# A change to a kernel

A Trainium2 kernel in Tile. Each change is traced through the code before it is run; then its result is given, and at the end why.

## The inputs

From the reference program:

~~~python
D_MODEL = 1024
BATCH = 1
SEQ = 512
DEPTH = 2
GRID_W = 64
CTX_LEN = 256
HEAD_DIM = 64
NA_HEADS = 8
NA_WIN_H = 8
NA_WIN_W = 16
GQA_Q_HEADS = 8
GQA_KV_HEADS = 2
GQA_REP = GQA_Q_HEADS // GQA_KV_HEADS
NA_WIDTH = NA_HEADS * HEAD_DIM
GQA_Q_WIDTH = GQA_Q_HEADS * HEAD_DIM
GQA_KV_WIDTH = GQA_KV_HEADS * HEAD_DIM
IN_SIZES = (NA_WIDTH, NA_WIDTH, NA_WIDTH, GQA_Q_WIDTH, GQA_KV_WIDTH, GQA_KV_WIDTH, D_MODEL, D_MODEL)
IN_COLS = sum(IN_SIZES)
IN_SPLITS = tuple(int(v) for v in np.cumsum(IN_SIZES)[:-1])
D_FF = -(-(8 * D_MODEL) // (3 * 256)) * 256
Q_BLOCK = 128
ROPE_THETA = 10000.0
EPS = 1e-6
SCALE = HEAD_DIM ** -0.5
kernel_name = "hybrid_natten_gqa_prefix_dit"
_drawn_inputs = setup_inputs
def setup_inputs(seed: int = 0) -> dict:
    key = jax.random.key(seed)
    ks = jax.random.split(key, 18)
    f32 = jnp.float32
    nrm = lambda k, shp, sc: jax.random.normal(k, shp, f32) * sc
    return {
        "x": nrm(ks[0], (BATCH, SEQ, D_MODEL), 1.0),
        "c": nrm(ks[1], (BATCH, D_MODEL), 1.0),
        "ctx": nrm(ks[2], (BATCH, CTX_LEN, D_MODEL), 1.0),
        "c_ctx": nrm(ks[3], (D_MODEL,), 1.0),
        "w_mod": nrm(ks[4], (DEPTH, D_MODEL, 6 * D_MODEL), D_MODEL ** -0.5),
        "b_mod": nrm(ks[5], (DEPTH, 6 * D_MODEL), 0.01),
        "norm1": 1.0 + nrm(ks[6], (DEPTH, D_MODEL), 0.02),
        "w_in": nrm(ks[7], (DEPTH, D_MODEL, IN_COLS), D_MODEL ** -0.5),
        "na_rpb": nrm(ks[8], (DEPTH, NA_HEADS, 2 * NA_WIN_H - 1, 2 * NA_WIN_W - 1), 0.1),
        "q_gain": 1.0 + nrm(ks[9], (DEPTH, HEAD_DIM), 0.02),
        "k_gain": 1.0 + nrm(ks[10], (DEPTH, HEAD_DIM), 0.02),
        "w_pa": nrm(ks[11], (DEPTH, NA_WIDTH, D_MODEL), NA_WIDTH ** -0.5),
        "w_pb": nrm(ks[12], (DEPTH, GQA_Q_WIDTH, D_MODEL), GQA_Q_WIDTH ** -0.5),
        "w_o": nrm(ks[13], (DEPTH, D_MODEL, D_MODEL), D_MODEL ** -0.5),
        "norm2": 1.0 + nrm(ks[14], (DEPTH, D_MODEL), 0.02),
        "w_ffn_in": nrm(ks[15], (DEPTH, D_MODEL, 2 * D_FF), D_MODEL ** -0.5),
        "w_ffn_out": nrm(ks[16], (DEPTH, D_FF, D_MODEL), D_FF ** -0.5),
        "final_norm": 1.0 + nrm(ks[17], (D_MODEL,), 0.02),
    }
def setup_inputs(seed=0):
    import zlib
    import numpy as np
    out = dict(_drawn_inputs(seed))
    spreads = {}
    factors = {'b_mod': 2.969,
     'norm1': 8.0,
     'na_rpb': 8.0,
     'q_gain': 8.0,
     'k_gain': 8.0,
     'norm2': 2.89,
     'final_norm': 2.86}
    for name, (base, spread) in spreads.items():
        noise = np.random.default_rng([zlib.crc32(name.encode()), seed]).standard_normal(out[name].shape)
        drawn = base * np.exp(spread * noise) if base else spread * noise
        out[name] = __import__('jax').numpy.asarray(drawn.astype(out[name].dtype))
    for name, factor in factors.items():
        out[name] = (out[name] * factor).astype(out[name].dtype)
    return out
~~~

## The kernel

This version passes the check below. Parts that the changes do not touch are left out, as marked.

~~~python
# ... lines 1 to 3 stand in the diff
import concourse.tile as tile
from concourse import mybir
from concourse.bass_utils import run_bass_kernel_spmd
F32 = mybir.dt.float32
F32R = mybir.dt.float32r
AF = mybir.ActivationFunctionType
ALU = mybir.AluOpType
AX = mybir.AxisListType
PSUM = bass.MemoryType.PSUM
DRAM = bass.MemoryType.DRAM
P = 128
D = 1024
KB = D // P
S = 512
CTX = 256
T = S + CTX
DEPTH = 2
HD = 64
# ... lines 22 to 28 left out
BIG = 3.0e38
COLS = dict(nq=(0, 4), nk=(512, 4), gq=(1536, 4), gk=(2048, 1), gv=(2176, 1), ga=(2304, 8), gb=(3328, 8))
ORDER = ("gk", "gv", "gq", "nk", "nq", "ga", "gb")
BLOCK = {}
for _n in ORDER:
# ... lines 34 to 39 stand in the diff
        self.uid = 0
    def name(self, s):
        self.uid += 1
        return f"{s}{self.uid}"
    def slot(self, n, dt=F32, cols=T):
        return self.spool.tile([P, cols], dt, tag="s", name=self.name(n))
    def ps(self, tag, n="ps", cols=512):
        return self.psum.tile([P, cols], F32, tag=tag, bufs=self.pbufs[tag], name=self.name(n))
    def weight(self, src, cols):
        nc = self.nc
        raw = self.wpool.tile([P, cols], F32, tag="wr", name=self.name("wr"))
        nc.sync.dma_start(raw, src)
        hi = self.wpool.tile([P, cols], F32R, tag="wh", name=self.name("wh"))
        nc.scalar.activation(hi, raw, AF.Copy)
# ... lines 54 to 60 stand in the diff
        for k in range(nk):
            c = slice(k * P, (k + 1) * P)
            for i, (u, v) in enumerate(((whi, rhi), (whi, rlo), (wlo, rhi))):
                nc.tensor.matmul(
# ... lines 65 to 70 stand in the diff
        nc.scalar.activation(hi[:, :n], src, AF.Copy)
        nc.gpsimd.tensor_tensor(lo[:, :n], src, hi[:, :n].bitcast(F32), op=ALU.subtract)
        return hi, lo
    def constants(self, pool):
# ... lines 75 to 79 left out
        self.ccol = load("ccol", [P, KB * 2])
        self.ident = load("ident", [P, P])
        self.bmod = load("bmod", [P, DEPTH, 48])
        self.norms = load("norms", [P, 2 * DEPTH + 1, KB])
# ... lines 84 to 95 left out
        nc.vector.tensor_scalar(self.qgain, self.gain[:, 0:DEPTH], QSCALE, None, op0=ALU.mult)
        self.mod = [pool.tile([P, 2, 48], F32, name=f"mod{l}") for l in range(DEPTH)]
        self.A = [[pool.tile([P, 2, KB], F32, name=f"A{l}_{i}") for i in range(2)] for l in range(DEPTH)]
# ... lines 99 to 134 stand in the diff
            nc.vector.tensor_tensor_reduce(
                w, w, crow[:, 0], 1.0, 0.0, ALU.mult, ALU.add, self.mod[l][:, 0, n : n + 1])
    def mod_bias(self, l, lo, up):
# ... lines 138 to 159 left out
        sq = pool.tile([P, S], F32, tag="sq", name=self.name("sq"))
# ... lines 161 to 177 left out
    def modulated(self, l, i, x, acc, a, b, h, pool):
# ... lines 179 to 181 left out
        for k in range(KB):
# ... lines 183 to 191 left out
            nc.vector.scalar_tensor_tensor(
                lo[:, a:b], u, sh, hi[:, a:b].bitcast(F32), op0=ALU.add, op1=ALU.subtract)
    def project(self, l, what, j, h, spans, tag="g"):
        w = self.weight(self.d["win"][l, BLOCK[what, j]], D)
# ... lines 196 to 202 stand in the diff
        nc = self.nc
        sh = pool.tile([P, S], F32, tag="qt", name=self.name("sh"))
        nc.vector.stream_shuffle(sh, t[:, :S], [i ^ 1 for i in range(32)])
# ... lines 206 to 218 stand in the diff
        r = pool.tile([P, 16], F32, tag="hr", name=self.name("hr"))
        nc.vector.tensor_scalar(r[:, : 2 * nb], st[:, : 2 * nb], EPS, None, op0=ALU.add)
        nc.gpsimd.tensor_tensor(r[:, : 2 * nb], r[:, : 2 * nb], self.expo[:, : 2 * nb], op=ALU.pow)
# ... lines 222 to 232 stand in the diff
        for a, b in spans:
            rb = self.ps("g", "rb")
# ... lines 235 to 238 left out
        hi = pool.tile([P, T], F32R, tag="qt", name=self.name("khi"))
        lo = pool.tile([P, T], F32R, tag="qt", name=self.name("klo"))
# ... lines 241 to 243 left out
        for v in range(2):
# ... lines 245 to 250 left out
            out.append(two)
        return out
# ... lines 253 to 261 stand in the diff
            src = tp[:, : b - a].rearrange("p (t v c) -> p v t c", v=2, c=HD)
            for v in range(2):
                o = out[v][:].rearrange("p (t x c) -> p x t c", x=2, c=HD)[:, :, a // P : b // P]
# ... lines 265 to 282 stand in the diff
            row = slice(v * HD, (v + 1) * HD)
# ... lines 284 to 318 stand in the diff
                nc.scalar.activation(o[:, 0], src, AF.Copy)
                nc.vector.tensor_tensor(o[:, 1], src, o[:, 0].bitcast(F32), op=ALU.subtract)
    def na_q(self, l, j, h, spans, qs):
        nc = self.nc
# ... lines 323 to 329 stand in the diff
                row = slice(v * HD, (v + 1) * HD)
                for f, u, o in moves:
                    to = slice(o, o + u - f)
                    nc.scalar.activation(hi[row, to], ps[row, f:u], AF.Copy, scale=QSCALE)
                    nc.vector.scalar_tensor_tensor(
                        lo[row, to], ps[row, f:u], QSCALE, hi[row, to].bitcast(F32), op0=ALU.mult, op1=ALU.subtract)
        for v in range(2):
            row, oth = slice(v * HD, (v + 1) * HD), slice((1 - v) * HD, (2 - v) * HD)
            for t in qs[2 * j + v]:
                nc.sync.dma_start(t[oth, :n].bitcast(F32), t[row, :n].bitcast(F32))
    def soften(self, p, s, pool):
# ... lines 341 to 347 stand in the diff
        lo = pool.tile([P, 512], F32R, tag="pt", name=self.name("ptl"))
        nc.scalar.activation(hi, tp, AF.Copy)
        nc.vector.tensor_tensor(lo, tp, hi[:].bitcast(F32), op=ALU.subtract)
        return hi, lo
    def join(self, y, out, head, moves, pool):
        nc = self.nc
        ys = pool.tile([P, 256], F32, tag="ys", bufs=2, name=self.name("ys"))
        nc.scalar.activation(ys[0:HD], y[HD:P, 0:256], AF.Copy)
# ... lines 356 to 366 stand in the diff
                    nc.tensor.matmul(s[:, lo:up], qt[:, b * P : (b + 1) * P], k[:, lo:up], start=first, stop=not first)
            m = pool.tile([P, 2], F32, tag="m", bufs=4, name=self.name("m"))
            nc.vector.tensor_reduce(m[:, 0:1], s[:, :T], axis=AX.X, op=ALU.min)
            c = 2 * b + v
            nc.vector.tensor_tensor(m[:, 0:1], m[:, 0:1], r[:, c : c + 1], op=ALU.mult)
            p = pool.tile([P, T], F32, tag="p", name=self.name("p"))
# ... lines 373 to 446 stand in the diff
            else:
                parts = [(0, P, P * b), (P, 256, 0)]
# ... lines 449 to 456 left out
            kind = (0, 1, 1, 2)[b]
            nc.vector.tensor_tensor_reduce(
                z, s[:, 0:512], bias[kind], 1.0, BIG, ALU.add, ALU.min, m[:, 0:1])
# ... lines 460 to 467 stand in the diff
                    to = 2 * j + b if c else 2 * b + j
# ... lines 469 to 520 stand in the diff
        ):
            pool_ = _Bufs(pool, dict(z=4, pt=8))
            masks = pool.tile([P, 3, 256], F32, name=self.name("masks"))
            nc.sync.dma_start(masks, d["masks"])
            sets = []
            for a in range(2):
                ts = [pool.tile([P, 512], F32, name=self.name(f"bm{a}_{k}_")) for k in range(3)]
# ... lines 528 to 561 stand in the diff
                hi, lo = self.halves(t[:, :n], n)
                yh[0].append(hi)
                yh[1].append(lo)
            for j in range(KB):
# ... lines 566 to 572 stand in the diff
                else:
                    hi, lo = self.slot("mh", F32R), self.slot("ml", F32R)
# ... lines 575 to 639 left out
    def run(self):
        nc, tc, d = self.nc, self.tc, self.d
        joint = [(0, S), (S, T)]
        with (
# ... lines 644 to 650 stand in the diff
            self.pbufs = dict(a=8)
            h = ([], [])
            with (
# ... lines 654 to 677 stand in the diff
                    tc.tile_pool(name=f"m{l}", bufs=1, reuse_waits="tile") as pool_,
# ... lines 679 to 696 stand in the diff
                        nc.sync.dma_start(x[k][:, :n], d["x"][k] if l == 0 else xd[k])
                    h2 = self.out_proj(l, merged, x, groups, pool)
# ... lines 699 to 721 left out
class _Bufs:
    def __init__(self, pool, bufs):
        self.pool, self.bufs = pool, bufs
    def tile(self, shape, dt, tag=None, bufs=None, name=None):
        return self.pool.tile(shape, dt, tag=tag, bufs=bufs or self.bufs[tag], name=name)
# ... lines 727 to 732 left out
    half = HD // 2
# ... lines 734 to 739 left out
    masks = np.full((P, 3, 256), BIG, f)
    for kind, b in enumerate((0, 1, 3)):
# ... lines 742 to 745 left out
    return dict(cos=cos, sin=sin, masks=masks, ident=np.eye(P, dtype=f))
def _layout(a):
# ... lines 748 to 751 left out
    def blocks(m):
        k, n = m.shape
        return m.reshape(k // P, P, n // P, P).transpose(2, 1, 0, 3).reshape(n // P, P, k)
    win = []
    for l in range(DEPTH):
        parts = [blocks(w[l][:, COLS[n][0] : COLS[n][0] + P * COLS[n][1]]) for n in ORDER]
        v = w[l][:, 1024:1536].reshape(2, 4, P, 2, 256).transpose(3, 0, 2, 1, 4).reshape(4, P, D)
# ... lines 759 to 765 stand in the diff
    two = lambda g: np.concatenate([g, g], axis=-1)
    d = dict(
        x=x.T.reshape(KB, P, T),
        ccol=np.stack([a["c"][0], a["c_ctx"]]).reshape(2, KB, P).transpose(2, 1, 0).reshape(P, KB * 2),
        crow=np.stack([a["c"][0], a["c_ctx"]]),
        bmod=a["b_mod"].reshape(DEPTH, 48, P).transpose(2, 0, 1),
# ... lines 772 to 778 stand in the diff
        wo=np.stack([blocks(a["w_o"][l]) for l in range(DEPTH)]),
        wfi=np.stack([blocks(fi[l]) for l in range(DEPTH)]),
        wfo=np.stack([blocks(a["w_ffn_out"][l]) for l in range(DEPTH)]),
        rpb=a["na_rpb"][:, :, dr, dc],
# ... lines 783 to 788 left out
    dram = {k: nc.dram_tensor(k, v.shape, mybir.dt.from_np(v.dtype), kind="ExternalInput").ap() for k, v in arrays.items()}
# ... lines 790 to 797 left out
~~~

## The check

Each version is built for the chip and then run in the instruction-level simulator with its race detector on. The run must end, and the outputs must be finite and agree with the reference within bounds. A version can fail by a data race, a semaphore race, a deadlock, NaN or inf, wrong values, a read of memory that it has not written, or a refusal by the build. The simulator fills memory that was never written with NaN and refuses most reads of bytes that still belong to an earlier tile. Tile gives a tile its slot at its first write; tiles of one tag take their slots in the order in which the code first writes them, while other ready work may be reordered; a deadlock over slots is found when the kernel is built.

## Change 1, to the kernel above

~~~diff
--- before.py
+++ after.py
@@ -1,3 +1,4 @@
+from collections import deque
 import numpy as np
 import concourse.bass as bass
 import concourse.bacc as bacc
@@ -34,6 +35,66 @@
     for _j in range(COLS[_n][1]):
         BLOCK[_n, _j] = len(BLOCK)
 NV0 = len(BLOCK)
+COL = 0.216 / 512
+PASS = 0.109
+def drain(steps):
+    while True:
+        try:
+            next(steps)
+        except StopIteration as e:
+            return e.value
+class Flow:
+    def __init__(self, fillers):
+        self.clock = 0.0
+        self.fillers = [[steps, 0.0, may] for steps, _, may in fillers]
+        self.total = sum(cost for _, cost, _ in fillers) or 1.0
+        self.spent = 0.0
+    def until(self, latency):
+        return Until(self.clock + latency)
+    def fill(self):
+        for f in self.fillers[:2]:
+            steps, wake, may = f
+            if wake > self.clock or not may():
+                continue
+            try:
+                v = next(steps)
+            except StopIteration:
+                self.fillers.remove(f)
+                return True
+            if isinstance(v, Until):
+                f[1] = v.t
+            else:
+                self.clock += v
+                self.spent += v
+            return True
+        return False
+    def run(self, steps, total):
+        mine = 0.0
+        for v in steps:
+            if isinstance(v, Until):
+                while self.clock < v.t and self.fill():
+                    pass
+                self.clock = max(self.clock, v.t)
+            else:
+                self.clock += v
+                mine += v
+                while self.spent / self.total < mine / total and self.fill():
+                    pass
+        while self.fillers:
+            if not self.fill():
+                self.clock += 0.5
+    def force(self, ready):
+        while not ready():
+            if not self.fill():
+                self.clock += 0.5
+class Until:
+    def __init__(self, t):
+        self.t = t
+class Item:
+    def __init__(self, scores, turns, values, free, ready, cost, done=None):
+        self.scores, self.turns, self.values, self.done = scores, turns, values, done
+        self.free, self.ready, self.cost = free, ready, cost
+        self.at = 0.0
 class Trunk:
     def __init__(self, tc, nc, dram):
         self.tc, self.nc, self.d = tc, nc, dram
@@ -54,7 +115,7 @@
         lo = self.wpool.tile([P, cols], F32R, tag="wl", name=self.name("wl"))
         nc.gpsimd.tensor_tensor(lo, raw, hi[:].bitcast(F32), op=ALU.subtract)
         return hi, lo
-    def gemm(self, ps, w, rhs, a, b, nk=KB):
+    def steps(self, ps, w, rhs, a, b, nk=KB):
         nc = self.nc
         whi, wlo = w
         rhi, rlo = rhs
@@ -65,6 +126,9 @@
                     ps[:, : b - a], u[:, c], v[k][:, a:b],
                     start=(k == 0 and i == 0), stop=(k == nk - 1 and i == 2),
                 )
+            yield 3 * (b - a) * COL
+    def gemm(self, *args):
+        drain(self.steps(*args))
     def halves(self, src, n, tag="s"):
         nc = self.nc
         hi, lo = self.slot("hi", F32R), self.slot("lo", F32R)
@@ -99,36 +163,45 @@
         self.G = [[pool.tile([P, 2, KB], F32, name=f"G{l}_{i}") for i in range(2)] for l in range(DEPTH)]
         t = pool.tile([P, KB * 2], F32, name="silu_t")
         self.silu(self.ccol, t)
+    def conditions(self, pool):
+        crow = pool.tile([P, 2, D], F32, name=self.name("crow"))
+        junk = pool.tile([P, D], F32, name=self.name("junk"))
+        for s in range(2):
+            self.nc.sync.dma_start(crow[:, s], self.d["crow"][s : s + 1].to_broadcast([P, D]))
+            self.silu(crow[:, s], junk)
+        return crow, junk
     def silu(self, c, t):
         nc = self.nc
         nc.scalar.activation(t, c, AF.Tanh, scale=0.5)
         nc.vector.scalar_tensor_tensor(t, t, 1.0, c, op0=ALU.add, op1=ALU.mult)
         nc.vector.tensor_scalar(c, t, 0.5, None, op0=ALU.mult)
-    def mod_head(self, pool):
+    def mod_head(self, pool, crow, junk):
         nc, d = self.nc, self.d
         ps = self.ps("a")
-        v = ps[:, 0:32].rearrange("p (i k s) -> p s i k", i=2, s=2)
-        m, bm = (t.rearrange("p ... (i k) -> p ... i k", k=KB) for t in (self.mod[0][:, :, 0:16], self.bmod[:, 0, 0:16]))
         for k in range(KB):
-            for i in (1, 0):
-                n = 8 * i + k
-                raw = pool.tile([P, D], F32, tag="wm", name=self.name("wm"))
-                nc.sync.dma_start(raw, d["wmod0"][n])
-                for j in range(KB):
-                    nc.tensor.matmul(
-                        ps[:, 2 * n : 2 * n + 2], raw[:, j * P : (j + 1) * P], self.ccol[:, 2 * j : 2 * j + 2],
-                        start=(j == 0), stop=(j == KB - 1),
-                    )
+            w = pool.tile([P, D], F32, tag="wm", name=self.name("wm"))
+            nc.sync.dma_start(w, d["wmodT"][k])
+            for s in (0, 1):
+                nc.vector.tensor_tensor_reduce(
+                    junk, w, crow[:, s], 1.0, 0.0, ALU.mult, ALU.add, self.mod[0][:, s, 8 + k : 9 + k])
+            raw = pool.tile([P, D], F32, tag="wm", name=self.name("wm"))
+            nc.sync.dma_start(raw, d["wmod0"][k])
+            for j in range(KB):
+                nc.tensor.matmul(
+                    ps[:, 2 * k : 2 * k + 2], raw[:, j * P : (j + 1) * P], self.ccol[:, 2 * j : 2 * j + 2],
+                    start=(j == 0), stop=(j == KB - 1),
+                )
             for s in range(2):
-                nc.vector.tensor_tensor(m[:, s, :, k], v[:, s, :, k], bm[:, :, k], op=ALU.add)
-                nc.vector.scalar_tensor_tensor(
-                    self.A[0][0][:, s, k : k + 1], self.mod[0][:, s, 8 + k : 9 + k], 1.0,
-                    self.norms[:, 0, k : k + 1], op0=ALU.add, op1=ALU.mult)
+                sc = self.mod[0][:, s, 8 + k : 9 + k]
+                nc.vector.tensor_tensor(
+                    self.mod[0][:, s, k : k + 1], ps[:, 2 * k + s : 2 * k + s + 1], self.bmod[:, 0, k : k + 1], op=ALU.add)
+                nc.vector.tensor_scalar(sc, sc, self.bmod[:, 0, 8 + k : 9 + k], 1.0, op0=ALU.add, op1=ALU.add)
+                nc.vector.tensor_tensor(self.A[0][0][:, s, k : k + 1], sc, self.norms[:, 0, k : k + 1], op=ALU.mult)
     def mod_rest(self, l, pool, crow, junk, part):
         nc, d = self.nc, self.d
         for n in part:
             w = pool.tile([P, D], F32, tag="wm", name=self.name("wm"))
-            nc.sync.dma_start(w, d["wmodT"][l * 48 + n - 16])
+            nc.sync.dma_start(w, d["wmodT"][l * 48 + n - 8])
             if l == 0 or n < 16:
                 nc.vector.tensor_tensor_reduce(
                     junk, w, crow[:, 1], 1.0, 0.0, ALU.mult, ALU.add, self.mod[l][:, 1, n : n + 1])
@@ -196,7 +269,7 @@
         out = []
         for a, b in spans:
             ps = self.ps(tag, "pj")
-            self.gemm(ps, w, h, a, b)
+            yield from self.steps(ps, w, h, a, b)
             out.append((ps[:, : b - a], a, b))
         return out
     def rope(self, t, pool):
@@ -206,13 +279,18 @@
         nc.gpsimd.tensor_tensor(sh, sh, self.sin, op=ALU.mult)
         nc.vector.tensor_tensor(t[:, :S], t[:, :S], self.cos, op=ALU.mult)
         nc.vector.tensor_tensor(t[:, :S], t[:, :S], sh, op=ALU.add)
-    def head_rstd(self, parts, pool):
+    def head_squares(self, parts, pool):
+        out = []
+        for ps, a, b in parts:
+            sq = pool.tile([P, S], F32, tag="sq", name=self.name("sq"))
+            self.nc.scalar.activation(sq[:, : b - a], ps, AF.Square)
+            out.append(sq)
+        return out
+    def head_rstd(self, parts, sqs, pool):
         nc = self.nc
         st = self.ps("b", "st")
         nb = parts[-1][2] // P
-        for ps, a, b in parts:
-            sq = pool.tile([P, S], F32, tag="sq", name=self.name("sq"))
-            nc.scalar.activation(sq[:, : b - a], ps, AF.Square)
+        for (ps, a, b), sq in zip(parts, sqs):
             for t in range((b - a) // P):
                 c = 2 * (a // P + t)
                 nc.tensor.matmul(st[:, c : c + 2], sq[:, t * P : (t + 1) * P], self.hones, start=True, stop=True)
@@ -222,11 +300,14 @@
         return r
     def gqa_k(self, l, h, spans, pool):
         nc = self.nc
-        parts = self.project(l, "gk", 0, h, spans)
+        parts = yield from self.project(l, "gk", 0, h, spans)
         kg = pool.tile([P, T], F32, tag="qt", name=self.name("kg"))
         for ps, a, b in parts:
             nc.scalar.activation(kg[:, a:b], ps, AF.Copy, scale=self.gain[:, DEPTH + l : DEPTH + l + 1])
-        r = self.head_rstd(parts, pool)
+        sqs = self.head_squares(parts, pool)
+        yield None
+        r = self.head_rstd(parts, sqs, pool)
+        yield None
         rx = pool.tile([P, T], F32, tag="qt", name=self.name("rx"))
         nc.vector.tensor_copy(
             rx[:].rearrange("p (a b) -> p a b", b=HD), r[:, :12].unsqueeze(2).to_broadcast([P, 12, HD]))
@@ -253,9 +334,13 @@
     def gqa_v(self, l, h, spans, pool):
         nc = self.nc
         out = [self.slot("v", F32R) for _ in range(2)]
-        for ps, a, b in self.project(l, "gv", 0, h, spans):
-            vt = pool.tile([P, S], F32, tag="sq", name=self.name("vt"))
+        vts = []
+        for ps, a, b in (yield from self.project(l, "gv", 0, h, spans)):
+            vt = pool.tile([P, S], F32, tag="qt", name=self.name("vt"))
             nc.scalar.activation(vt[:, : b - a], ps, AF.Copy)
+            vts.append((vt, a, b))
+        yield None
+        for vt, a, b in vts:
             tp = self.ps("t", "tv")
             for t in range(0, b - a, P):
                 nc.tensor.transpose(tp[:, t : t + P], vt[:, t : t + P], self.ident)
@@ -265,18 +350,20 @@
                 nc.scalar.activation(o[:, 0], src[:, v], AF.Copy)
                 nc.vector.tensor_tensor(o[:, 1], src[:, v], o[:, 0].bitcast(F32), op=ALU.subtract)
         return out
-    def gqa_q(self, l, j, h, spans, pool):
-        nc = self.nc
-        parts = self.project(l, "gq", j, h, spans)
+    def gqa_q(self, l, j, h, spans, pool, out):
+        nc = self.nc
+        parts = yield from self.project(l, "gq", j, h, spans)
         n = spans[-1][1]
+        sqs = self.head_squares(parts, pool)
         qg = pool.tile([P, T], F32, tag="qt", name=self.name("qg"))
         for ps, a, b in parts:
             nc.scalar.activation(qg[:, a:b], ps, AF.Copy, scale=self.qgain[:, l : l + 1])
-        r = self.head_rstd(parts, pool)
+        yield self.flow.until(2.5)
+        r = self.head_rstd(parts, sqs, pool)
+        yield n // P * PASS * 2
         nr = pool.tile([P, 16], F32, tag="nr", name=self.name("nr"))
         nc.vector.tensor_scalar(nr[:, : n // HD], r[:, : n // HD], -1.0, None, op0=ALU.mult)
         self.rope(qg, pool)
-        out = []
         for v in range(2):
             t = self.slot("q", F32R)
             a, b = (0, HD) if v == 0 else (HD, 0)
@@ -284,35 +371,34 @@
             nc.scalar.activation(t[a : a + HD, :n], qg[row, :n], AF.Copy)
             nc.vector.tensor_tensor(
                 t[b : b + HD, :n], qg[row, :n], t[a : a + HD, :n].bitcast(F32), op=ALU.subtract)
-            out.append((t, r, nr, v))
-        return out
+            out[2 * j + v] = (t, r, nr, v)
     def na_k(self, l, j, h, spans, keys):
         nc = self.nc
         for v in range(2):
             keys[2 * j + v] = self.slot("k", F32R)
-        for ps, a, b in self.project(l, "nk", j, h, spans):
+        for ps, a, b in (yield from self.project(l, "nk", j, h, spans)):
             for v in range(2):
                 t = keys[2 * j + v]
                 row = slice(v * HD, (v + 1) * HD)
                 nc.scalar.activation(t[0:HD, a:b], ps[row], AF.Copy)
                 nc.vector.tensor_tensor(t[HD:P, a:b], ps[row], t[0:HD, a:b].bitcast(F32), op=ALU.subtract)
-    def na_v(self, l, half, h, vals, part):
-        nc = self.nc
-        if part == 0:
-            self.vw = [self.weight(self.d["win"][l, NV0 + 2 * half + g], D) for g in range(2)]
-            for v in range(4):
-                vals[4 * half + v] = self.slot("v", F32R)
-        for tp in (0, 1) if part == 0 else (2,):
+    def na_v(self, l, half, h, vals):
+        nc = self.nc
+        vw = [self.weight(self.d["win"][l, NV0 + 2 * half + g], D) for g in range(2)]
+        for v in range(4):
+            vals[4 * half + v] = self.slot("v", F32R)
+        for tp in range(3):
             ps = self.ps("g", "pv")
             for t in range(2):
                 tok = slice((2 * tp + t) * P, (2 * tp + t + 1) * P)
                 for k in range(KB):
-                    whi, wlo = self.vw[k // 4]
+                    whi, wlo = vw[k // 4]
                     c = slice((k % 4) * 256, (k % 4 + 1) * 256)
                     for i, (a, b) in enumerate(((h[0], whi), (h[1], whi), (h[0], wlo))):
                         nc.tensor.matmul(
                             ps[:, t * 256 : t * 256 + 256], a[k][:, tok], b[:, c],
                             start=(k == 0 and i == 0), stop=(k == KB - 1 and i == 2))
+                    yield 3 * 256 * COL
             for v in range(4):
                 o = vals[4 * half + v][:].rearrange("p (t x c) -> p x t c", x=2, c=HD)[:, :, 2 * tp : 2 * tp + 2]
                 src = ps[:].rearrange("p (t c) -> p t c", t=2)[:, :, v * HD : (v + 1) * HD]
@@ -323,7 +409,7 @@
         n = spans[-1][1]
         for v in range(2):
             qs[2 * j + v] = (self.slot("qh", F32R), self.slot("ql", F32R))
-        for ps, a, b in self.project(l, "nq", j, h, spans):
+        for ps, a, b in (yield from self.project(l, "nq", j, h, spans)):
             moves = [(64, 512, 0), (0, 64, 448)] if a < S else [(0, b - a, a)]
             for v in range(2):
                 hi, lo = qs[2 * j + v]
@@ -341,7 +427,7 @@
         nc = self.nc
         r = pool.tile([P, 1], F32, tag="rc", bufs=4, name=self.name("rc"))
         nc.vector.reciprocal(r, s)
-        nc.gpsimd.tensor_scalar(p, p, r, 1.0, op0=ALU.mult, op1=ALU.mult)
+        nc.vector.tensor_scalar(p, p, r, None, op0=ALU.mult)
     def split_t(self, tp, pool):
         nc = self.nc
         hi = pool.tile([P, 512], F32R, tag="pt", name=self.name("pth"))
@@ -356,11 +442,11 @@
         row = slice(HD * (head % 2), HD * (head % 2) + HD)
         for a, b, o in moves:
             nc.vector.tensor_tensor(out[row, o : o + b - a], y[0:HD, a:b], ys[0:HD, a:b], op=ALU.add)
-    def gqa_unit(self, head, q, kk, val, out, i, pool):
+    def gqa_pair(self, head, q, kk, val, out, i, pool, done=None):
         nc = self.nc
         qt, r, nr, v = q
-        ps_ = []
-        for b in (2 * i, 2 * i + 1):
+        ps_, pts = [], []
+        def scores(b):
             s = self.ps("s", "sc", 1024)
             for k, first in ((kk[0], True), (kk[1], False)):
                 for lo, up in ((0, S), (S, T)):
@@ -373,74 +459,84 @@
             nc.scalar.activation(p, s[:, :T], AF.Exp, bias=m[:, 0:1], scale=nr[:, c : c + 1], accum_out=m[:, 1:2])
             self.soften(p, m[:, 1:2], pool)
             ps_.append(p)
-        pts = []
-        for k in range(0, 6, 2):
+        def turn(k):
             tp = self.ps("t", "tp")
             for b in range(2):
                 for j in range(2):
                     nc.tensor.transpose(
                         tp[:, (2 * j + b) * P : (2 * j + b + 1) * P], ps_[b][:, (k + j) * P : (k + j + 1) * P], self.ident)
             pts.append(self.split_t(tp, pool))
-        y = self.ps("b", "y")
-        for hl in range(2):
-            for k in range(6):
-                j = k % 2
-                nc.tensor.matmul(
-                    y[:, 0:256], val[:, k * P : (k + 1) * P], pts[k // 2][hl][:, j * 256 : (j + 1) * 256],
-                    start=(hl == 0 and k == 0), stop=(hl == 1 and k == 5))
-        self.join(y, out, head, [(0, 256, 256 * i)], pool)
-    def ctx_unit(self, head, scores, val, out, r, nr, v, pool):
-        nc = self.nc
-        s = self.ps("s", "cs")
-        scores(s)
-        m = pool.tile([P, 4], F32, tag="mc", bufs=4, name=self.name("m"))
-        nc.vector.tensor_reduce(
-            m[:, 0:2], s[:, 0:512].rearrange("p (a b) -> p a b", a=2), axis=AX.X, op=ALU.min)
-        if r is not None:
-            rr = r[:].rearrange("p (t v) -> p v t", v=2)[:, v, 4:6]
-            nc.vector.tensor_tensor(m[:, 0:2], m[:, 0:2], rr, op=ALU.mult)
-        p = pool.tile([P, 512], F32, tag=self.ptag, name=self.name("p"))
-        for b in range(2):
-            c = slice(b * 256, (b + 1) * 256)
-            scale = -1.0 if nr is None else nr[:, 8 + 2 * b + v : 9 + 2 * b + v]
-            nc.scalar.activation(
-                p[:, c], s[:, c], AF.Exp, bias=m[:, b : b + 1], scale=scale, accum_out=m[:, 2 + b : 3 + b])
-            self.soften(p[:, c], m[:, 2 + b : 3 + b], pool)
-        tp = self.ps("t", "tp")
-        for k in range(2):
+        def values():
+            y = self.ps("b", "y")
+            for hl in range(2):
+                for k in range(6):
+                    j = k % 2
+                    nc.tensor.matmul(
+                        y[:, 0:256], val[:, k * P : (k + 1) * P], pts[k // 2][hl][:, j * 256 : (j + 1) * 256],
+                        start=(hl == 0 and k == 0), stop=(hl == 1 and k == 5))
+            self.join(y, out, head, [(0, 256, 256 * i)], pool)
+        return Item(
+            [lambda b=b: scores(b) for b in (2 * i, 2 * i + 1)], [lambda k=k: turn(k) for k in (0, 2, 4)], values,
+            3.6, 4.6, (2 * T * COL, 4 * PASS, 12 * 256 * COL), done)
+    def ctx_item(self, head, score, val, out, r, nr, v, pool, done):
+        nc = self.nc
+        ps_, pts = [], []
+        def scores():
+            s = self.ps("s", "cs")
+            score(s)
+            m = pool.tile([P, 4], F32, tag="mc", bufs=4, name=self.name("m"))
+            nc.vector.tensor_reduce(
+                m[:, 0:2], s[:, 0:512].rearrange("p (a b) -> p a b", a=2), axis=AX.X, op=ALU.min)
+            if r is not None:
+                rr = r[:].rearrange("p (t v) -> p v t", v=2)[:, v, 4:6]
+                nc.vector.tensor_tensor(m[:, 0:2], m[:, 0:2], rr, op=ALU.mult)
+            p = pool.tile([P, 512], F32, tag=self.ptag, name=self.name("p"))
             for b in range(2):
-                nc.tensor.transpose(
-                    tp[:, (2 * k + b) * P : (2 * k + b + 1) * P],
-                    p[:, b * 256 + k * P : b * 256 + (k + 1) * P], self.ident)
-        pt = self.split_t(tp, pool)
-        y = self.ps("b", "y")
-        for hl in range(2):
+                c = slice(b * 256, (b + 1) * 256)
+                scale = -1.0 if nr is None else nr[:, 8 + 2 * b + v : 9 + 2 * b + v]
+                nc.scalar.activation(
+                    p[:, c], s[:, c], AF.Exp, bias=m[:, b : b + 1], scale=scale, accum_out=m[:, 2 + b : 3 + b])
+                self.soften(p[:, c], m[:, 2 + b : 3 + b], pool)
+            ps_.append(p)
+        def turn():
+            p = ps_[0]
+            tp = self.ps("t", "tp")
             for k in range(2):
-                nc.tensor.matmul(
-                    y[:, 0:256], val[:, (4 + k) * P : (5 + k) * P], pt[hl][:, k * 256 : (k + 1) * 256],
-                    start=(hl == 0 and k == 0), stop=(hl == 1 and k == 1))
-        self.join(y, out, head, [(0, 256, S)], pool)
-    def gqa_ctx(self, head, q, kk, val, out, pool):
+                for b in range(2):
+                    nc.tensor.transpose(
+                        tp[:, (2 * k + b) * P : (2 * k + b + 1) * P],
+                        p[:, b * 256 + k * P : b * 256 + (k + 1) * P], self.ident)
+            pts.append(self.split_t(tp, pool))
+        def values():
+            y = self.ps("b", "y")
+            for hl in range(2):
+                for k in range(2):
+                    nc.tensor.matmul(
+                        y[:, 0:256], val[:, (4 + k) * P : (5 + k) * P], pts[0][hl][:, k * 256 : (k + 1) * 256],
+                        start=(hl == 0 and k == 0), stop=(hl == 1 and k == 1))
+            self.join(y, out, head, [(0, 256, S)], pool)
+        return Item([scores], [turn], values, 3.6, 5.0, (4 * 256 * COL, 4 * PASS, 4 * 256 * COL), done)
+    def gqa_ctx(self, head, q, kk, val, out, pool, done=None):
         qt, r, nr, v = q
-        def scores(s):
+        def score(s):
             for b in range(2):
                 for k, first in ((kk[0], True), (kk[1], False)):
                     self.nc.tensor.matmul(
                         s[:, b * 256 : (b + 1) * 256], qt[:, S + b * P : S + (b + 1) * P], k[:, S:T],
                         start=first, stop=not first)
-        self.ctx_unit(head, scores, val, out, r, nr, v, pool)
-    def na_ctx(self, head, q, k, val, out, pool):
-        def scores(s):
+        return self.ctx_item(head, score, val, out, r, nr, v, pool, done)
+    def na_ctx(self, head, q, k, val, out, pool, done=None):
+        def score(s):
             for b in range(2):
                 for i in range(2):
                     self.nc.tensor.matmul(
                         s[:, b * 256 : (b + 1) * 256], q[i][:, S + b * P : S + (b + 1) * P], k[:, S:T],
                         start=(i == 0), stop=(i == 1))
-        self.ctx_unit(head, scores, val, out, None, None, 0, pool)
-    def na_unit(self, head, q, k, val, bias, out, i, pool):
-        nc = self.nc
-        zs = []
-        for b in (2 * i, 2 * i + 1):
+        return self.ctx_item(head, score, val, out, None, None, 0, pool, done)
+    def na_pair(self, head, q, k, val, bias, out, i, pool, done=None):
+        nc = self.nc
+        zs, pt = [], []
+        def scores(b):
             s = self.ps("s", "sc")
             if b < 3:
                 parts = [(0, 256, P * b)]
@@ -460,8 +556,7 @@
             nc.scalar.activation(z, z, AF.Exp, bias=m[:, 0:1], scale=-1.0, accum_out=m[:, 1:2])
             self.soften(z, m[:, 1:2], pool)
             zs.append(z)
-        pt = []
-        for c in range(2):
+        def turn(c):
             tp = self.ps("t", "tp")
             for b in range(2):
                 for j in range(2):
@@ -469,52 +564,109 @@
                     nc.tensor.transpose(
                         tp[:, to * P : (to + 1) * P], zs[b][:, (2 * c + j) * P : (2 * c + j + 1) * P], self.ident)
             pt.append(self.split_t(tp, pool))
-        y = self.ps("b", "y")
-        m0 = 2 * i
-        todo = [(4, 1, 0, 0, 256), (5, 1, 256, 0, 256), (m0 + 1, 0, 128, 0, 256), (m0, 0, 0, 0, 128), ((m0 + 2) % 4, 0, 384, 128, 256)]
-        for hl in range(2):
-            for n, (kb, c, src, lo, up) in enumerate(todo):
-                nc.tensor.matmul(
-                    y[:, lo:up], val[:, kb * P : (kb + 1) * P], pt[c][hl][:, src : src + up - lo],
-                    start=(hl == 0 and n == 0), stop=(hl == 1 and n == 4), skip_group_check=True)
-        self.join(y, out, head, [(0, 256, 64)] if i == 0 else [(0, 192, 320), (192, 256, 0)], pool)
+        def values():
+            y = self.ps("b", "y")
+            m0 = 2 * i
+            todo = [(4, 1, 0, 0, 256), (5, 1, 256, 0, 256), (m0 + 1, 0, 128, 0, 256), (m0, 0, 0, 0, 128),
+                    ((m0 + 2) % 4, 0, 384, 128, 256)]
+            for hl in range(2):
+                for n, (kb, c, src, lo, up) in enumerate(todo):
+                    nc.tensor.matmul(
+                        y[:, lo:up], val[:, kb * P : (kb + 1) * P], pt[c][hl][:, src : src + up - lo],
+                        start=(hl == 0 and n == 0), stop=(hl == 1 and n == 4), skip_group_check=True)
+            self.join(y, out, head, [(0, 256, 64)] if i == 0 else [(0, 192, 320), (192, 256, 0)], pool)
+        return Item(
+            [lambda b=b: scores(b) for b in (2 * i, 2 * i + 1)], [lambda c=c: turn(c) for c in range(2)], values,
+            1.6, 3.2, (4 * 256 * COL, 4 * PASS, 10 * PASS), done)
+    def attend(self, items):
+        flow = self.flow
+        free = deque([0.0] * self.pbufs["s"])
+        prev = None
+        for make in items + [None]:
+            cur = make() if make else None
+            turned = deque([0.0, 0.0])
+            todo = deque(cur.scores if cur else [])
+            def score():
+                yield Until(free.popleft())
+                todo.popleft()()
+                yield cur.cost[0]
+                free.append(flow.clock + cur.free)
+                cur.at = flow.clock + cur.ready
+            if todo:
+                yield from score()
+            if prev:
+                for t in prev.turns:
+                    yield Until(max(prev.at, turned.popleft()))
+                    t()
+                    yield prev.cost[1]
+                    turned.append(flow.clock + 1.6)
+            while todo:
+                yield from score()
+            if prev:
+                yield Until(turned[-1] + 0.4)
+                prev.values()
+                yield prev.cost[2]
+                if prev.done:
+                    prev.done()
+            prev = cur
     def mixing(self, l, h, last):
         nc, tc, d = self.nc, self.tc, self.d
         joint = [(0, S), (S, T)]
         spans = joint[:1] if last else joint
-        vals, keys, qs = {}, {}, {}
+        n = spans[-1][1]
+        block = 3 * D * n // P * COL
+        whole = 3 * D * T // P * COL
+        always = lambda: True
+        vals, keys, qs, gqs, yb = {}, {}, {}, {}, {}
+        pe = mybir.EngineType.PE
         self.ptag = "p"
-        self.pbufs = dict(s=1, t=2, b=1, g=3)
+        self.pbufs = dict(s=1, t=2, b=2, g=2)
+        yd = [self.dpool.tile([P, T], F32, name=f"yd{l}_{j}") for j in range(4)]
         with (
             tc.tile_pool(name=f"psA{l}", bufs=1, space=PSUM, reuse_waits="tile") as self.psum,
             tc.tile_pool(name=f"w1_{l}", bufs=1, reuse_waits="tile") as pool,
         ):
             pool = _Bufs(pool, dict(qt=4, sq=2, hr=4, nr=4, p=3, pt=9))
-            kk = self.gqa_k(l, h, joint, pool)
-            vv = self.gqa_v(l, h, joint, pool)
-            gq = self.gqa_q(l, 0, h, spans, pool)
-            yb = [self.slot("yb") for _ in range(4)]
-            fill = [lambda j=j: self.na_k(l, j, h, joint, keys) for j in range(4)]
-            for half in range(2):
-                for part in range(2):
-                    fill.append(lambda half=half, part=part: self.na_v(l, half, h, vals, part))
-            for j in range(4):
-                nxt = None
-                for v in range(2):
-                    head = 2 * j + v
-                    g = head // 4
-                    for i in range(2):
-                        self.gqa_unit(head, gq[v], kk[g], vv[g], yb[j], i, pool)
-                        if v == 0 and i == 1 and j < 3:
-                            nxt = self.gqa_q(l, j + 1, h, spans, pool)
-                    if not last:
-                        self.gqa_ctx(head, gq[v], kk[g], vv[g], yb[j], pool)
-                    if fill:
-                        fill.pop(0)()
-                gq = nxt
+            fillers = [(self.gqa_q(l, j, h, spans, pool, gqs), block) for j in range(1, 4)]
+            nks = [(self.na_k(l, j, h, joint, keys), whole) for j in range(4)]
+            nvs = [(self.na_v(l, half, h, vals), 2 * whole) for half in range(2)]
+            fillers = [fillers[0], nks[1], nks[2], fillers[1], nks[3], nvs[0], fillers[2], nvs[1]]
+            self.flow = flow = Flow([(g, c, always) for g, c in fillers])
+            with tc.manual_schedule(engines={pe}):
+                gk, gv = self.gqa_k(l, h, joint, pool), self.gqa_v(l, h, joint, pool)
+                first = self.gqa_q(l, 0, h, spans, pool, gqs)
+                def product(steps):
+                    while isinstance(next(steps), float):
+                        pass
+                product(gk)
+                product(gv)
+                next(gk)
+                product(first)
+                vv = drain(gv)
+                kk = drain(gk)
+                drain(first)
+                drain(nks[0][0])
+                def spill(j):
+                    nc.sync.dma_start(yd[j][:, :n], yb[j][:, :n])
+                items = []
+                for head in range(8):
+                    j, g = head // 2, head // 4
+                    def item(kind, head, i, done, j=j, g=g):
+                        flow.force(lambda: head in gqs)
+                        if j not in yb:
+                            yb[j] = self.slot("yb")
+                        if kind:
+                            return self.gqa_ctx(head, gqs[head], kk[g], vv[g], yb[j], pool, done)
+                        return self.gqa_pair(head, gqs[head], kk[g], vv[g], yb[j], i, pool, done)
+                    parts = [(0, 0), (0, 1)] + ([] if last else [(1, 0)])
+                    for m, (kind, i) in enumerate(parts):
+                        done = (lambda j=j: spill(j)) if head % 2 and m == len(parts) - 1 else None
+                        items.append(lambda kind=kind, head=head, i=i, done=done, f=item: f(kind, head, i, done))
+                total = 16 * (4 * T * COL + 12 * PASS + 12 * 256 * COL) + (0 if last else 8 * 12 * PASS)
+                flow.run(self.attend(items), total)
         gates = []
         self.ptag = "z"
-        self.pbufs = dict(s=2, t=2, b=1, g=3)
+        self.pbufs = dict(s=2, t=2, b=2, g=2)
         with (
             tc.tile_pool(name=f"psB{l}", bufs=1, space=PSUM, reuse_waits="tile") as self.psum,
             tc.tile_pool(name=f"w2_{l}", bufs=1, reuse_waits="tile") as pool,
@@ -528,34 +680,56 @@
                 for t in ts:
                     nc.vector.memset(t[:, 256:512], 0.0)
                 sets.append(ts)
-            self.na_q(l, 0, h, spans, qs)
-            ya = [self.slot("ya") for _ in range(4)]
-            for j in range(4):
-                for v in range(2):
-                    head = 2 * j + v
-                    rp = pool.tile([P, 256], F32, tag="rp", bufs=2, name=self.name("rp"))
-                    nc.sync.dma_start(rp, d["rpb"][l, head])
-                    bias = sets[head % 2]
-                    for k in range(3):
-                        nc.gpsimd.tensor_tensor(bias[k][:, 0:256], masks[:, k], rp, op=ALU.subtract)
-                    for i in range(2):
-                        self.na_unit(head, qs[head], keys[head], vals[head], bias, ya[j], i, pool_)
-                    if not last:
-                        self.na_ctx(head, qs[head], keys[head], vals[head], ya[j], pool_)
-                    if v == 0 and j < 3:
-                        self.na_q(l, j + 1, h, spans, qs)
-                    if head >= 1:
-                        gates.append(self.gate(l, "gb", len(gates), h, spans, self.slot("gt"), "g"))
-        return ya, yb, gates
+            fin = [0]
+            def gate(j):
+                t = self.slot("gt")
+                gates.append(t)
+                yield from self.gate(l, "gb", j, h, spans, t, "g")
+            def room():
+                return len(gates) + 1 <= 10 + 4 * fin[0] - 2 * len(qs)
+            gq = [(self.na_q(l, j, h, spans, qs), block, lambda j=j: fin[0] >= 2 * j - 2) for j in range(1, 4)]
+            gb = [(gate(j), block, lambda j=j: len(gates) > j or room()) for j in range(KB)]
+            self.flow = flow = Flow([gq[0], gb[0], gb[1], gq[1], gb[2], gb[3], gq[2], gb[4], gb[5], gb[6], gb[7]])
+            with tc.manual_schedule(engines={pe}):
+                drain(self.na_q(l, 0, h, spans, qs))
+                ya = [self.slot("ya") for _ in range(4)]
+                bias = {}
+                def item(kind, head, i, done):
+                    j = head // 2
+                    flow.force(lambda: head in qs)
+                    if head not in bias:
+                        rp = pool.tile([P, 256], F32, tag="rp", bufs=2, name=self.name("rp"))
+                        nc.sync.dma_start(rp, d["rpb"][l, head])
+                        bias[head] = sets[head % 2]
+                        for k in range(3):
+                            nc.gpsimd.tensor_tensor(bias[head][k][:, 0:256], masks[:, k], rp, op=ALU.subtract)
+                    if kind:
+                        return self.na_ctx(head, qs[head], keys[head], vals[head], ya[j], pool_, done)
+                    return self.na_pair(head, qs[head], keys[head], vals[head], bias[head], ya[j], i, pool_, done)
+                def finish():
+                    fin[0] += 1
+                items = []
+                for head in range(8):
+                    parts = [(0, 0), (0, 1)] + ([] if last else [(1, 0)])
+                    for m, (kind, i) in enumerate(parts):
+                        done = finish if m == len(parts) - 1 else None
+                        items.append(lambda kind=kind, head=head, i=i, done=done: item(kind, head, i, done))
+                total = 16 * (8 * 256 * COL + 18 * PASS) + (0 if last else 8 * 12 * PASS)
+                flow.run(self.attend(items), total)
+        return ya, yd, gates
     def gate(self, l, what, j, h, spans, t, tag):
-        for ps, a, b in self.project(l, what, j, h, spans, tag):
+        for ps, a, b in (yield from self.project(l, what, j, h, spans, tag)):
             self.nc.scalar.activation(t[:, a:b], ps, AF.Tanh, scale=0.5)
         return t
-    def merge(self, l, h, ya, yb, gates, spans, pool):
+    def merge(self, l, h, ya, yd, gates, spans, pool):
         nc, d = self.nc, self.d
         n = spans[-1][1]
         mb = []
         merged = ([], [])
+        yb = []
+        for t in yd:
+            yb.append(self.slot("yb"))
+            nc.sync.dma_start(yb[-1][:, :n], t[:, :n])
         for br, (gname, y) in enumerate((("gb", yb), ("ga", ya))):
             yh = ([], [])
             for t in y:
@@ -566,7 +740,7 @@
                 if br == 0 and j < len(gates):
                     t = gates[j]
                 else:
-                    t = self.gate(l, gname, j, h, spans, pool.tile([P, T], F32, tag="t", name=self.name("t")), "a")
+                    t = drain(self.gate(l, gname, j, h, spans, pool.tile([P, T], F32, tag="t", name=self.name("t")), "a"))
                 w = self.weight(d["wp"][l, 1 - br, j], 512)
                 if br == 0:
                     mb.append(self.slot("mb"))
@@ -644,7 +818,7 @@
             tc.tile_pool(name="const", bufs=1) as cpool,
             tc.tile_pool(name="w", bufs=1) as wpool,
             tc.tile_pool(name="s", bufs=46) as self.spool,
-            tc.tile_pool(name="dram", bufs=1, space=DRAM) as dpool,
+            tc.tile_pool(name="dram", bufs=1, space=DRAM) as self.dpool,
         ):
             self.wpool = _Bufs(wpool, dict(wr=2, wh=3, wl=3))
             norm = dict(acc=2, sq=2, u=2, rs=2)
@@ -654,24 +828,25 @@
                 tc.tile_pool(name="ps0", bufs=1, space=PSUM, reuse_waits="tile") as self.psum,
                 tc.tile_pool(name="n0", bufs=1, reuse_waits="tile") as pool,
             ):
-                pool = _Bufs(pool, dict(norm, wm=6))
                 self.constants(cpool)
+                crow, junk = self.conditions(pool)
+                pool = _Bufs(pool, dict(norm, wm=5))
                 x, acc = [], [None, None]
                 for k in range(KB):
                     x.append(self.slot("x"))
                     nc.sync.dma_start(x[k], d["x"][k])
                     for g, (a, b) in enumerate(joint):
                         acc[g] = self.square(x[k], a, b, pool, acc[g])
-                self.mod_head(pool)
+                self.mod_head(pool, crow, junk)
                 for g, (a, b) in enumerate(joint):
                     self.modulated(0, 0, x, acc[g], a, b, h, pool)
-            xd = [dpool.tile([P, S], F32, name=f"xd{k}") for k in range(KB)]
+            xd = [self.dpool.tile([P, S], F32, name=f"xd{k}") for k in range(KB)]
             for l in range(DEPTH):
                 last = l == DEPTH - 1
                 spans = joint[:1] if last else joint
                 groups = [(0, 256), (256, 512)] if last else joint
                 n = spans[-1][1]
-                ya, yb, gates = self.mixing(l, h, last)
+                ya, yd, gates = self.mixing(l, h, last)
                 self.pbufs = dict(a=8)
                 with (
                     tc.tile_pool(name=f"psM{l}", bufs=1, space=PSUM, reuse_waits="tile") as self.psum,
@@ -679,18 +854,13 @@
                 ):
                     pool = _Bufs(pool_, dict(norm, t=2, wm=2))
                     if l == 0:
-                        crow = pool_.tile([P, 2, D], F32, name="crow")
-                        for s in range(2):
-                            nc.sync.dma_start(crow[:, s], d["crow"][s : s + 1].to_broadcast([P, D]))
-                        junk = pool_.tile([P, D], F32, name="junk")
-                        for s in range(2):
-                            self.silu(crow[:, s], junk)
+                        crow, junk = self.conditions(pool_)
                         self.mod_rest(0, pool, crow, junk, range(16, 48))
                         self.mod_bias(0, 16, 48)
                         self.derive(0, 1)
                         self.gates(0, 0)
                         self.gates(0, 1)
-                    merged = self.merge(l, h, ya, yb, gates, spans, pool)
+                    merged = self.merge(l, h, ya, yd, gates, spans, pool)
                     x = []
                     for k in range(KB):
                         x.append(self.slot("x"))
@@ -759,7 +929,8 @@
         win.append(np.concatenate(parts + [v]))
     wm = a["w_mod"]
     fi = a["w_ffn_in"].reshape(DEPTH, D, 2, FB, P).transpose(0, 1, 3, 2, 4).reshape(DEPTH, D, 2 * FF)
-    wmt = wm.transpose(0, 2, 1).reshape(DEPTH * 48, P, D)[16:]
+    wmt = wm.transpose(0, 2, 1).reshape(DEPTH, 48, P, D)
+    wmt = np.concatenate([wmt[0, 8:], wmt[1]])
     q, k = np.arange(P), np.arange(256)
     dr = (k % 8)[None] - (q % 8)[:, None] + 7
     dc = np.clip((k // 8)[None] - 8 - (q // 8)[:, None], -(WIN_W - 1), WIN_W - 1) + WIN_W - 1
@@ -772,7 +943,7 @@
         norms=np.stack([a["norm1"][0], a["norm2"][0], a["norm1"][1], a["norm2"][1], a["final_norm"]])
         .reshape(2 * DEPTH + 1, KB, P).transpose(2, 0, 1),
         gain=np.concatenate([two(a["q_gain"]), two(a["k_gain"])]).T,
-        wmod0=blocks(wm[0][:, : 2 * D]),
+        wmod0=blocks(wm[0][:, :D]),
         wmodT=wmt,
         win=np.stack(win),
         wp=np.stack([np.stack([blocks(a["w_pa"][l]), blocks(a["w_pb"][l])]) for l in range(DEPTH)]),
~~~

### Trace

1. Hunks in order.
 - `drain`, `Flow`, `Until`, `Item`: Python bookkeeping that decides the trace order.
 - `steps`/`gemm`: the matmuls become a generator.
 - `conditions`, `mod_head`: `crow` (8 KiB) and `junk` (4 KiB) come to pool `n0`. The scale half moves to `tensor_tensor_reduce`. The `wmodT` index shifts.
 - `project`, `gqa_k/v/q`, `na_k/v/q`: generators, with `head_squares` split from `head_rstd`; tags `qt`, `sq`, `hr`, `g`, `b`.
 - `soften`: Pool to Vector.
 - `gqa_pair`, `ctx_item`, `na_pair`, `attend`: scores, turns and values split apart.
 - `mixing`: `b=2, g=2`, manual PE order, `yd` in DRAM.
 - `merge`: reloads `yb`.
 - `run`, `_layout`: wm 6 to 5, new `wmodT` slices, `wmod0` halved.

2. Layout. `np.concatenate([wmt[0, 8:], wmt[1]])` puts layer 0 block n at n-8 and layer 1 block n at 40+n. `l * 48 + n - 8` gives both. `mod_head` reads `wmodT[k]`, which is block 8+k, the scale. `sc` becomes scale+bias+1, and `A` is sc times the norm. The shift half comes from `wmod0[k]`, with bmod column k. The later `mod_bias(0, 16, 48)` does not touch columns 8–15. `crow` has passed through `silu` before `mod_head`. The values agree.

3. Operands. `nc.vector.tensor_scalar(p, p, r, None, op0=ALU.mult)` takes a [P,1] scalar in SBUF. The adds reading `ps[:, 2*k+s]` have one PSUM input each. Both are legal on VectorE, and GpSimd gains no PSUM operand.

4. PSUM. Phase A: s is 1024 fp32 columns, two banks, plus t 2, b 2, g 2, so eight. Phase B: 2+2+2+2, eight. The Trainium skill's PSUM page gives eight 2 KiB banks, so both fill it exactly.

5. SBUF in `n0`. Slots are 46 × 3072 = 141312 B and weights 8 × 4096 = 32768 B. `n0` has wm 20480, crow 8192, junk 4096 and the norm tags. The tile widths for `acc`, `u`, `rs` and some constants are left out. If each norm buffer is 2048 B, `n0` is 49152 B, against about 46700 B for the passing `w1` (12288+4096+9216+18432+2048 and small tiles). So this phase may become the largest by some 2.4 KiB, and the total cannot be formed. This stays an open risk, not a finding.

6. Phase A start, PE order. `product(gk)` takes two g tiles, and the kg copy and two sq are traced before its `yield None`. `product(gv)` takes two g, evacuated to two qt. `next(gk)` runs the st matmuls, freeing both sq. `product(first)` takes two g, two sq and the fourth qt. `drain(gv)` frees the vt tiles, after which rx and sh fit in qt. khi and klo then join kg and qg: four. Nothing waits on a later PE instruction.

7. Phase A pipeline. p=3: prev holds two, the first score of cur takes the third, and prev's turns come before cur's second score. pt=9 against six per pair, released by `values` before the next turns. s=1: the next score needs the exp of the former, whose p is free. hr: five tiles in all, and gk's is dead after rx. nr: four tiles for four.

8. Fillers in A: can two hold g at once? `fill` always tries the first of two, and the second runs only while the first sleeps. A gq sleeps at `until(2.5)`, after its squares and qg copies are traced, and on waking uses b only. So one unfinished projection holds g.

9. Tag s in A: h 16, v 2, kk four if two per group (lines left out), keys 8, vals 8, gq up to 8, yb. All together would exceed 46. Filler costs: three gq, three nk at 7.776 each and two nv at 15.55. With free=3.6 and one s, idle per head is about 12, so `nv1` (after 62.2) starts around head 5. By then gq0, gq1 and the first group's kk and v are dead: about 40 slots. The pacing closes it.

10. Tag s in B: h 16, keys 8, vals 8, ya 4 leave 10. Each finished head frees 2 q, 1 k, 1 v, which is exactly `10 + 4 * fin[0] - 2 * len(qs)`. gq1 at fin≥2: 12+4 ≤ 18. gq2 at fin≥4: 16+8 ≤ 26. It fits.

11. Fillers in B, layer 0: here the first may be blocked by `may()` while the second is mid-projection. If gb2 had begun when `fin` reached 2, gq1 would overtake it, needing two g beside gb2's. With g=2, and gb2 already in its second span, the PE would wait on a tile freed only after later PE work: a deadlock. Does it happen? gb2 can start only once S, the filler time spent, reaches 3 × 7.776 = 23.328.

12. Running the clock by hand. The ratio is 85.536/55.68 = 1.536. Item 0 ends at clock 2.808, S 1.944. After item 0's values, S 6.804. Head 0's first finish comes at own work 7.816, S 12.96. Head 1: after its first pair S 16.848; after its second, S 21.06. The ctx turn, the next score and the wait to 37.288 bring S to 23.004. `finish` then sets fin=2 at own work 14.768. gb1 still lacks one 0.324 step, so gb2 has not begun, and gq1 enters next, unblocked.

13. The next such place: gq2 waits on fin≥4, at own work 28.67, pace 44.05. Overshoot seen is about one unit, while gb4 could begin only past 46.656. It is unblocked on arrival. Later gb limits are 10 for 8 gates. `force` always finds its gq within the window. In layer 1 there is one span: an overtaken gate holds one g and the gq one, so two suffice.

14. Phase B tags: z=4 against three or four live, pt=8 against four per pair. `bias` for head h rewrites `sets[h % 2]` after head h-2's scores are traced.

15. DRAM. `spill` writes `yd[j][:, :n]` after the last join of pair j, and `merge` reads the same columns. Join covers 0–512, and 512–768 when not last. These are pool tiles like `xd`, so the dependency is tracked, and each name is unique per layer.

16. Weighing. No certain fault was found. The riskiest access is the g tile handover in phase B, closed by `fin[0] >= 2 * j - 2` being met before gb1 ends, by two 0.324 steps. The unformed `n0` space total and a slot deadlock remain the possible failures. The forecast is a pass.

Verdict before the run: it passes the check (chance of passing: 73 in 100).

### Result

The version passed the check.

## Why change 1 passed

A near version deadlocked:

~~~text
DeadlockException: Deadlock detected!
Tile sq106_658 (needed by I-659, InstActivation from kernel.py::286) is waiting for a slot of tag 'sq' of pool 'w1_0' (bufs=2); all of that tag's slots are held by vt97_588, vt98_590.
Tile wh200_1099 (needed by I-1100, InstActivation from kernel.py::114) is waiting for a slot of tag 'wh' of pool 'w' (bufs=3); all of that tag's slots are held by wh130_741, wh140_819, wh154_897.
Tile wr262_1398 (needed by I-1399, InstDMACopy from kernel.py::112) is waiting for a slot of tag 'wr' of pool 'w' (bufs=2); all of that tag's slots are held by wr199_1097, wr223_1233.
[cut]
~~~

From that version to this one:

~~~diff
--- before.py
+++ after.py
@@ -202,5 +202,5 @@
         for n in part:
             w = pool.tile([P, D], F32, tag="wm", name=self.name("wm"))
-            nc.sync.dma_start(w, d["wmodT"][l * 40 + n - 8])
+            nc.sync.dma_start(w, d["wmodT"][l * 48 + n - 8])
             if l == 0 or n < 16:
                 nc.vector.tensor_tensor_reduce(
@@ -337,5 +337,5 @@
         vts = []
         for ps, a, b in (yield from self.project(l, "gv", 0, h, spans)):
-            vt = pool.tile([P, S], F32, tag="sq", name=self.name("vt"))
+            vt = pool.tile([P, S], F32, tag="qt", name=self.name("vt"))
             nc.scalar.activation(vt[:, : b - a], ps, AF.Copy)
             vts.append((vt, a, b))
@@ -643,6 +643,6 @@
                 next(gk)
                 product(first)
+                vv = drain(gv)
                 kk = drain(gk)
-                vv = drain(gv)
                 drain(first)
                 drain(nks[0][0])
~~~

The tightest point is the start of the first `with tc.manual_schedule(engines={pe})`, where PE keeps the written order.

In the near version both `vt` tiles filled tag `sq` (bufs=2) while `product(first)` traced the q squares. The message says so: `sq106_658` waits, and the slots are held by `vt97_588` and `vt98_590`. Those are released only by the transposes in `drain(gv)`, which stood after `drain(gk)`. Likely the cycle closes through `rb = self.ps("g", "rb")`: both `g` tiles belong to the q projection until its squares and copy have run, so the PE instructions that write `rb` (their lines are left out), which precede the transposes on PE, cannot start. The printed part of the message does not name them.

Here `tag="qt"` leaves `sq` to the squares; `kg`, two `vt` and `qg` fill the four `qt` slots exactly. `vv = drain(gv)` then runs before `kk = drain(gk)`, so the `vt` slots are free for `rx` and `sh`. The retag alone would, by the code, leave `rx` waiting on slots that only later transposes release (not run). The third line that differs, the `wmodT` index, has no part in the deadlock; by the code, `l * 40 + n - 8` would read the wrong blocks in layer 1.

The rule is from the check's slot statement and the message: no tile may wait for a slot whose release comes, in the fixed PE order, after a PE instruction that depends on that tile.

On a chip. No chip run of this version is shown, and a pass in the simulator leaves that open.

The trace in hindsight. The forecast was right. Step 6 decided it: it traced the `sq`, `g` and `qt` slots and the early `drain(gv)`, which cover the `sq` wait that the near version's message names. Step 16 is false: "by two 0.324 steps". Recounted, filler time is 23.004 when `fin` reaches 2 and `gb1` ends at 23.328, one step, as step 12 says. The other numbers recount correctly. Steps 5 and 9 rested on left-out lines (norm tile widths, the number of `kk` slots), step 9 also on a rough idle figure, and step 13 on an estimated overshoot. The pass settles that the space fits and that the build met no slot deadlock.

To carry over. When a change fixes an engine's order and splits producers from consumers, count each tag's live tiles at every pause, and check that whatever releases them stands earlier in that order than the instructions that depend on the waiting tile.
